# A change to a kernel

A Trainium2 kernel in raw Bass. Each change is traced through the code before it is run; then its result is given, and at the end why.

## The inputs

From the reference program:

~~~python
D_MODEL = 1024
BATCH = 1
SEQ = 512
DEPTH = 2
GRID_W = 64
CTX_LEN = 256
EPS = 1e-6
RET_HEADS = 8
RET_DV = D_MODEL // RET_HEADS
RET_DK = RET_DV // 2
RET_CHUNK = 128
ROPE_BASE = 10000.0
CONF_WIDTH = D_MODEL // 2
CONF_TAPS = 31
HY_WIDTH = D_MODEL // 2
HY_ORDER = 2
HY_SHORT_TAPS = 3
HY_BANDS = 16
HY_EMB = 2 * HY_BANDS + 1
HY_HIDDEN = 64
HY_DECAY_SHORT_PCT = 0.3
HY_DECAY_LONG_PCT = 1.5
HY_DECAY_TARGET = 1e-2
PEER_HEADS = 8
PEER_NKEYS = 128
PEER_EXPERTS = PEER_NKEYS * PEER_NKEYS
PEER_DKEY = D_MODEL // PEER_HEADS
PEER_TOPK = 16
PEER_TOKEN_BLOCK = 128
N_BRANCH = 3
OFF_Q = 0
OFF_K = OFF_Q + RET_HEADS * RET_DK
OFF_V = OFF_K + RET_HEADS * RET_DK
OFF_G = OFF_V + RET_HEADS * RET_DV
OFF_CONF = OFF_G + RET_HEADS * RET_DV
OFF_HY = OFF_CONF + 2 * CONF_WIDTH
OFF_GATE = OFF_HY + (HY_ORDER + 1) * HY_WIDTH
IN_COLS = OFF_GATE + N_BRANCH * D_MODEL
kernel_name = "hybrid_retention_conformer_hyena_peer_dit"
~~~

The reference program's inputs, by name, type and shape:

~~~text
x: float32 [1, 512, 1024]
c: float32 [1, 1024]
ctx: float32 [1, 256, 1024]
c_ctx: float32 [1024]
ada_w: float32 [2, 1024, 6144]
ada_b: float32 [2, 6144]
norm1_g: float32 [2, 1024]
norm2_g: float32 [2, 1024]
w_in: float32 [2, 1024, 8704]
ret_decay_logit: float32 [2, 2, 8]
ret_gn_g: float32 [2, 1024]
w_br_ret: float32 [2, 1024, 1024]
conf_dw_w: float32 [2, 31, 512]
conf_dw_b: float32 [2, 512]
conf_ln_g: float32 [2, 512]
conf_ln_b: float32 [2, 512]
w_br_conf: float32 [2, 512, 1024]
hy_short_w: float32 [2, 3, 1536]
hy_short_b: float32 [2, 1536]
hy_w1: float32 [2, 33, 64]
hy_b1: float32 [2, 64]
hy_freq: float32 [2, 64]
hy_w2: float32 [2, 64, 64]
hy_b2: float32 [2, 64]
hy_w3: float32 [2, 64, 2048]
hy_b3: float32 [2, 2048]
hy_bias: float32 [2, 2, 512]
w_br_hy: float32 [2, 512, 1024]
w_out: float32 [2, 1024, 1024]
peer_wq: float32 [2, 1024, 1024]
peer_keys: float32 [2, 8, 2, 128, 64]
peer_u: float32 [2, 16384, 1024]
peer_v: float32 [2, 16384, 1024]
final_g: float32 [1024]
~~~

## The kernel

This version passes the check below. Parts that the changes do not touch are left out, as marked.

~~~python
import math
from contextlib import ExitStack
import numpy as np
import concourse.bass as bass
from concourse import mybir
F32 = mybir.dt.float32
U32 = mybir.dt.uint32
F32R = mybir.dt.float32r
ALU = mybir.AluOpType
ACT = mybir.ActivationFunctionType
AX = mybir.AxisListType
ds = bass.ds
P = 128
D = 1024
KC = D // P
SEQ, CTX = 512, 256
DEPTH = 2
# ... lines 18 to 26 left out
NMIX, NQ = 92, 8
# ... lines 28 to 37 left out
        self.sem = stack.enter_context(nc.semaphore(name))
        self.base = 0
    def at(self, n):
        return n + self.base
    def add(self, n):
        self.base += n
def build(nc, xT, cT, ctxT, final_g, ada, mix, peer_u, peer_uv, peer_rows, peer_v, par, hw1, hw2, hw3, keys, k_mats, k_rope,
          k_dec, k_decc, k_feat_x, k_feat_c, k_win_x, k_win_c, k_dft_x, k_dft_c, out):
    stack = ExitStack()
    with stack:
        M0 = -(-(14208 + NPAR + 265) // 8) * 8
# ... lines 49 to 51 left out
        ps = stack.enter_context(nc.psum_tensor("psum", [P, 8, 512], F32))
        spec_d = nc.dram_tensor("spec_scratch", (2, 2, P, 4 * 2 * 512), F32, kind="Internal").ap()
        gate_d = nc.dram_tensor("gate_scratch", (NK, P, SEQ), F32, kind="Internal").ap()
        ctx_rows_d = nc.dram_tensor("ctx_rows_scratch", (2, P, D), F32, kind="Internal").ap()
        ctx_ids_d = nc.dram_tensor("ctx_ids_scratch", (2, P, P), U32, kind="Internal").ap()
        ctx_gates_d = nc.dram_tensor("ctx_gates_scratch", (2, P, P), F32, kind="Internal").ap()
# ... lines 58 to 61 left out
        bank_free = new("bank_free")
# ... lines 63 to 65 left out
        pe_a, pe_b = new("pe_first"), new("pe_second")
# ... lines 67 to 83 left out
        ctx_in, ctx_free, ctx_gelu = new("ctx_slots_loaded"), new("ctx_rows_free"), new("ctx_gelu_ready")
        ctx_rows_in = [new(f"ctx_rows_loaded_{k}") for k in range(6)]
# ... lines 86 to 91 left out
        def area(at, *shape):
            n = int(np.prod(shape))
            v = flat(at, n)
            if len(shape) == 2:
                v = v.rearrange("p (a b) -> p a b", b=shape[1])
            if len(shape) == 3:
                v = v.rearrange("p (a b c) -> p a b c", b=shape[1], c=shape[2])
            return v
        T_OF = {"X": SEQ, "C": CTX}
        res_flat = {"X": area(0, 4096), "C": area(4096, 2048)}
        res = {s: v.rearrange("p (a t) -> p a t", t=T_OF[s]) for s, v in res_flat.items()}
# ... lines 103 to 106 left out
        ident, rotate, mean_d, mean_c, mean_h, ones, iota = (mats[:, n, :] for n in range(7))
        pars = area(14208, NPAR)
        o = 14208 + NPAR
        mod = area(o, 48, 2)
# ... lines 111 to 116 stand in the diff
        eps = area(o + 264, 1)
        SEG = {"X": 0, "C": 1}
        def par_of(name):
            a, n = PCOL[name]
            return pars[:, a:a + n]
# ... lines 122 to 129 stand in the diff
            runs.append(("peer", l, 0, 4))
        tables = {"ada": ada, "mix": mix}
        order = [(r, l, n + k) for r, l, n, m in runs for k in range(m)]
# ... lines 133 to 140 left out
        def load_ahead(eng, n):
            at, j = place[0] + 4, 0
            ahead = order[at:at + n]
            while j < len(ahead):
                kind, l, first = ahead[j]
# ... lines 146 to 165 left out
        def pe_linear(pe, first, n, act, T):
            with pe.Fori(0, n // 4) as i:
                for k in range(4):
                    pe.wait_ge(loaded[k].sem, loaded[k].at(16 * i + (4 * first + 16)))
                    pe.wait_ge(bank_free.sem, bank_free.at(4 * i + (first + k + 1)))
# ... lines 171 to 174 left out
        def split_tensor(name, at, *shape):
            return nc.alloc_sbuf_tensor_at(name, [P] + list(shape), F32R, offset=sb_at + 4 * at)
# ... lines 177 to 197 left out
        def skewed(eng, n, prepare, finish, begun, more, unrolled=False):
# ... lines 199 to 214 left out
        def pe_split_linear(pe, hi2, first, n0, n, x, T):
            with pe.Fori(0, n // 4) as i:
                for k in range(4):
                    pe.wait_ge(block_lo.sem, block_lo.at(4 * i + (n0 + k + 1)))
                    pe.wait_ge(bank_free.sem, bank_free.at(4 * i + (first + k + 1)))
# ... lines 220 to 224 left out
        ctx_weight = area(M0 + 38312, P)
        ctx_id = area(M0 + 38160, P).bitcast(U32)
        ctx_gate = area(M0 + 38032, P)
        ctx_h = area(M0 + 37008, D)
        ctx_out = area(8192, D)
        def gather_ctx(pool, table, bufs, first, end, freed=0):
            for q in range(end - first):
                if q >= len(bufs):
                    pool.wait_ge(ctx_free.sem, ctx_free.at(freed + q - len(bufs) + 1))
# ... lines 234 to 254 stand in the diff
        def counted_ctx(bufs, n):
            for k in range(len(bufs)):
                ctx_rows_in[k].add(16 * len(range(k, n, len(bufs))))
            ctx_free.add(n)
# ... lines 259 to 264 left out
        def load_filter_features(sp, s):
            T = T_OF[s]
            k_feat = k_feat_x if s == "X" else k_feat_c
            sp.dma_start(area(M0 + 36096 + (512 if s == "C" else 0), T)[0:EMB, :], k_feat).then_inc(filter_in[0].sem, 16)
        def load_filter_tables(sp, s):
# ... lines 270 to 272 left out
            sp.dma_start(area(M0 + 16512, nt * T_OF[s]), k_dft[0]).then_inc(filter_in[2].sem, 16)
        with nc.Block() as block:
            @block.sync
            def _(sp):
                for k in range(4):
                    sp.dma_start(ring[:, k, :], ada[0, k]).then_inc(loaded[k].sem, 16)
                sp.dma_start(res_flat["X"], xT).then_inc(consts_in.sem, 16)
                sp.dma_start(res_flat["C"], ctxT).then_inc(consts_in.sem, 16)
# ... lines 281 to 289 left out
            def _(act):
                act.wait_ge(consts_in.sem, consts_in.at(80))
                act.activation(cs_sig, cs, ACT.Sigmoid).then_inc(act_a.sem, 1)
            @block.vector
            def _(dve):
                dve.memset(eps, EPS)
                dve.memset(lt[:, 0, :], 0.0).then_inc(bank_free.sem, 4)
                dve.wait_ge(act_a.sem, act_a.at(1))
                dve.tensor_tensor(cs, cs, cs_sig, ALU.mult)
# ... lines 299 to 337 left out
                def _(sp):
                    load_ahead(sp, 48)
                @block.tensor
                def _(pe):
                    with pe.Fori(0, 4) as i:
                        pe_ada(pe, 3 * i)
                @block.scalar
                def _(act):
                    with act.Fori(0, 4) as i:
                        act_ada(act, 3 * i)
                @block.vector
                def _(dve):
                    dve_ada(dve)
# ... lines 351 to 354 left out
                def _(sp):
                    sp.dma_start(pars, par[l]).then_inc(consts_in.sem, 16)
                @block.scalar
                def _(act):
                    act.wait_ge(dve_a.sem, dve_a.at(1))
                    act.activation(lt[:, 1, :], lt[:, 0, :], ACT.Exp).then_inc(act_a.sem, 1)
# ... lines 361 to 397 left out
        def stage_filters(l, s):
# ... lines 399 to 411 left out
            ne = nt // 2
# ... lines 413 to 416 left out
            parts = area(M0, 2, 2, 512)
# ... lines 418 to 426 left out
                def _(sp):
                    if l == 0 and s == "X":
                        load_filter_tables(sp, s)
                    sp.wait_ge(spectrum_made.sem, spectrum_made.at(2 * nt))
                    for o in range(2):
                        sp.dma_start(spec_d[SEG[s], o, :, 0:nt * 1024], flat(a + 3072 + nt * 1024 * o, nt * 1024))\
                          .then_inc(store_done.sem, 16)
                    sp.wait_ge(store_done.sem, store_done.at(32))
# ... lines 435 to 553 left out
        def stage_norm(s, norm, dst, rs):
            T = T_OF[s]
            with nc.Block() as block:
# ... lines 557 to 571 left out
                def _(pe):
                    for kc in range(KC):
                        pe.wait_ge(act_a.sem, act_a.at(kc + 1))
                        last = pe.matmul(ps[:, 7, 0:T], mean_d, dst[:, kc, :], start=kc == 0, stop=kc == KC - 1)
                    last.then_inc(pe_a.sem, 1)
                @block.vector
                def _(dve):
                    dve.wait_ge(root_ready.sem, root_ready.at(1))
                    dve.reciprocal(rs, rs)
                    dve.drain()
                    for kc in range(KC):
                        dve.tensor_tensor(dst[:, kc, :], res[s][:, kc, :], rs, ALU.mult).then_inc(dve_a.sem, 1)
# ... lines 584 to 587 left out
        def places(s):
# ... lines 589 to 604 left out
            m["project_split"] = (split_tensor("pu_hi" + s, r, KC, T), split_tensor("pu_lo" + s, r + 4096, KC, T),
                                  split_tensor("p_ring_hi" + s, r + 8192, 2, 1024))
            m["merge_split"] = (split_tensor("mu_hi" + s, b + 8192, KC, T), split_tensor("mu_lo" + s, b + 12288, KC, T),
                                split_tensor("m_ring_hi" + s, b + 16384, 2, 1024))
            m["branch_split"] = (split_tensor("hc_hi" + s, r + 2048, 4, T), split_tensor("hc_lo" + s, b + 20600, 4, T),
# ... lines 610 to 616 stand in the diff
            off = 0 if full else 4
            tmp = area(m["ret"], 4, T)
            qk, v, g = m["qk"], m["v"], m["g"]
# ... lines 620 to 642 stand in the diff
                    pe_split_linear(pe, hi2, 0, 0, n_qk, (u_hi, u_lo), T)
                    with pe.Fori(0, 2) as i:
                        for k in range(4):
                            pe.wait_ge(loaded[k].sem, loaded[k].at(16 * i + (4 * n_qk + 16)))
                            pe.wait_ge(bank_free.sem, bank_free.at(4 * i + (n_qk + k + 1)))
# ... lines 648 to 655 left out
                def _(act):
                    def rounder(first, n0):
                        return lambda j, k: act_round_block(act, hi2, j + first, n0, k)
                    def sigmoid(first):
                        def finish(i, k):
                            act.wait_ge(blocks_done.sem, blocks_done.at(4 * i + (first + k + 1)))
                            act.wait_ge(bank_free.sem, bank_free.at(4 * i + (first + k + 1)))
                            act.activation(tmp[:, k, :], ps[:, k, 0:T], ACT.Sigmoid).then_inc(gate_ready.sem, 1)
# ... lines 664 to 669 stand in the diff
                        skewed(act, 8, rounder(16, 8), sigmoid(16), False, True)
                        glu = sigmoid(24)
                        skewed(act, 8, rounder(24, 16), lambda i, k: glu(i, k) if k % 2 else None, True, True)
                        skewed(act, 12, rounder(32, 24), nothing, True, False)
                @block.vector
                def _(dve):
                    def rest(n0):
                        return lambda j, k: dve_rest_block(dve, hi2, j + n0, k)
                    def keep_qk(i, k):
                        dve.wait_ge(blocks_done.sem, blocks_done.at(4 * i + (k + 1)))
                        dve.tensor_copy(qk[:, ds(4 * T * i + (off + k) * T, T)], ps[:, k, 0:T]).then_inc(bank_free.sem, 1)
                    def keep_v(i, k):
                        dve.wait_ge(blocks_done.sem, blocks_done.at(4 * i + (n_qk + k + 1)))
                        dve.tensor_copy(v[:, :, ds(4 * P * i + k * P, P)],
                                        ps[:, k, 0:T].rearrange("p (a b) -> p a b", b=P)).then_inc(bank_free.sem, 1)
                    def keep_g(i, k):
                        dve.wait_ge(gate_ready.sem, gate_ready.at(4 * i + (k + 1)))
                        dve.tensor_tensor(g[:, ds(4 * T * i + k * T, T)], ps[:, k, 0:T], tmp[:, k, :], ALU.mult)\
                           .then_inc(bank_free.sem, 1)
                    cp_flat = m["cp"].rearrange("p a b -> p (a b)")
                    cstep = T + 2 * HALF
                    def keep_glu(i, k):
                        if k % 2:
                            dve.wait_ge(gate_ready.sem, gate_ready.at(2 * i + (8 + (k + 1) // 2)))
                            dve.tensor_tensor(cp_flat[:, ds(2 * cstep * i + (k // 2) * cstep + HALF, T)],
# ... lines 695 to 708 stand in the diff
                        dve.tensor_copy(hp_flat[:, ds(4 * hstep * i + k * hstep + 1, T)], ps[:, k, 0:T]).then_inc(bank_free.sem, 1)
# ... lines 710 to 719 stand in the diff
                                keep_v(i, k)
# ... lines 721 to 732 stand in the diff
                        dve.tensor_copy(ctx_v, v)
            if full:
                gate_ready.add(12)
            if beside:
# ... lines 737 to 742 stand in the diff
            block_lo.add(total - 8)
            streamed(total, total)
        def stage_rope(m):
            a = m["rest"]
            cos, sin, t = area(a, 512), area(a + 512, 512), area(a + 1024, 2, 512)
            qk = m["qk"]
            with nc.Block() as block:
                @block.sync
                def _(sp):
                    sp.dma_start(cos, k_rope[0]).then_inc(consts_in.sem, 16)
                    sp.dma_start(sin, k_rope[1]).then_inc(consts_in.sem, 16)
                @block.tensor
                def _(pe):
                    for n in range(8):
                        if n >= 2:
                            pe.wait_ge(dve_a.sem, dve_a.at(n - 1))
                        pe.matmul(ps[:, n % 2, :], rotate, qk[:, n * 512:(n + 1) * 512], start=True, stop=True)\
                          .then_inc(pe_a.sem, 1)
                @block.vector
                def _(dve):
                    dve.wait_ge(consts_in.sem, consts_in.at(32))
                    for n in range(8):
                        x = qk[:, n * 512:(n + 1) * 512]
                        dve.wait_ge(pe_a.sem, pe_a.at(n + 1))
# ... lines 767 to 773 left out
        def stage_retention(s, m):
            T, nt = m["T"], m["nt"]
            own = [("own", j) for j in range(nt)]
            tiles = own + ([("ctx", j) for j in range(2)] if s == "X" else [])
# ... lines 778 to 798 left out
            qk, v, g = m["qk"], m["v"], m["g"]
# ... lines 800 to 809 left out
            with nc.Block() as block:
                @block.sync
                def _(sp):
                    sp.dma_start(lag, k_dec).then_inc(consts_in.sem, 16)
                    sp.dma_start(decc.rearrange("p a b -> p (a b)"), k_decc).then_inc(consts_in.sem, 16)
                @block.scalar
                def _(act):
                    def exponentials(x, c):
                        act.wait_ge(exponents.sem, exponents.at(x + (c + 1)))
                        table = tables[c % 2]
# ... lines 820 to 879 left out
                def _(dve):
# ... lines 881 to 895 left out
                    def end(x, c):
# ... lines 897 to 916 left out
                    def step(x, c):
                        if c % 2 == 0:
                            stage_pair(x, c)
                        table, table_c = tables[c % 2], tables_c[c % 2]
# ... lines 921 to 948 left out
        def stage_conformer(s, m):
# ... lines 950 to 962 left out
            with nc.Block() as block:
                @block.sync
                def _(sp):
                    sp.dma_start(m["fwd"].rearrange("p a b c -> p (a b c)"), m["k_dft"][0]).then_inc(consts_in.sem, 16)
                    load_ahead(sp, 16)
# ... lines 968 to 1014 left out
                def _(dve):
                    def merge(i, k):
                        dve.wait_ge(blocks_done.sem, blocks_done.at(4 * i + (k + 1)))
                        dve.wait_ge(gate_ready.sem, gate_ready.at(2 * i + (k + 1) // 2))
                        dve.tensor_tensor(mg[:, ds(2 * T * i + (k // 2) * T, T)], ps[:, k, 0:T], tmp[:, k - 1, :], ALU.mult)\
                           .then_inc(bank_free.sem, 2)
# ... lines 1021 to 1040 left out
                    dve.wait_ge(pe_a.sem, pe_a.at(1))
# ... lines 1042 to 1057 left out
            pe_a.add(2)
            root_ready.add(1)
            act_a.add(2)
            dve_a.add(3)
# ... lines 1062 to 1069 stand in the diff
            hs = area(a, 12, T)
            sums = [area(a + 6144 + 1024 * ne * odd, ne, 2, 512) for odd in range(2)]
# ... lines 1072 to 1076 left out
            ztm = m["hp_flat"][:, 4096:4096 + nt * 512].rearrange("p (a b) -> p a b", b=512)
            fwd, k_dft = m["fwd"], m["k_dft"]
# ... lines 1079 to 1094 stand in the diff
                        act.wait_ge(pe_a.sem, pe_a.at(u + 1))
                        for b in range(ne):
                            last = act.activation(ztm[:, 2 * b:2 * b + 2, half(u)], ps[:, b, :].rearrange("p (n c) -> p n c", c=256), ACT.Copy)
                        last.then_inc(act_a.sem, 1)
                    def keep_odd(u):
                        for k in range(ne):
                            f = ne * u + k
                            act.wait_ge(pe_b.sem, pe_b.at(f + 1))
# ... lines 1103 to 1110 stand in the diff
                    keep_odd(1)
                    keep(2)
                    keep_odd(2)
                    keep(3)
# ... lines 1115 to 1123 stand in the diff
                    if ne > 1:
                        sp.wait_ge(spectrum_read.sem, spectrum_read.at(1))
                        sp.dma_start(spec[1][1], spec_d[SEG[s], 1, :, 2048:4096]).then_inc(gates_in[0].sem, 16)
                @block.tensor
                def _(pe):
                    def turn(u):
# ... lines 1130 to 1138 left out
                        last.then_inc(pe_a.sem, 1)
# ... lines 1140 to 1176 left out
                    forward(3)
                    inverse(2)
# ... lines 1179 to 1187 stand in the diff
                            dve.wait_ge(gates_in[0].sem, gates_in[0].at(16))
                        if u == 2 and k == 0:
# ... lines 1190 to 1210 left out
                        last = dve.tensor_tensor(sums[1][:, k, :, half(u)], pair[:, 0], pair[:, 1], ALU.subtract)
                        if k == ne - 1:
# ... lines 1213 to 1219 stand in the diff
                            dve.wait_ge(pe_c.sem, pe_c.at(2 * u + c + 1))
                            zc = z[:, at, :]
                            pairs = zc.rearrange("p (m q) -> p m q", q=2)
                            dve.scalar_tensor_tensor(pairs, pairs, bias[:, 4 * o + at:4 * o + at + 1],
# ... lines 1224 to 1267 stand in the diff
            pe_b.add(4 * ne)
            pe_c.add(8)
            act_a.add(4)
            odd_out.add(4 * ne)
            spectrum_read.add(ne - 1)
# ... lines 1273 to 1279 stand in the diff
            part = area(m["rest"] + 8192, 4, T)
# ... lines 1281 to 1292 stand in the diff
                @block.tensor
                def _(pe):
                    def merge_block(i, n):
# ... lines 1296 to 1306 left out
                        if kind < 2:
                            pe.wait_ge(bank_free.sem, bank_free.at(12 * i + (3 * c + 1)))
# ... lines 1309 to 1337 left out
                def _(dve):
                    def merge(i, c):
# ... lines 1340 to 1347 left out
                        dve.tensor_tensor(x, x, part[:, 2 * (c % 2), :], ALU.add).then_inc(bank_free.sem, 3)
# ... lines 1349 to 1352 left out
                    for i in range(2):
                        for n in range(12):
                            if 12 * i + n < 23:
# ... lines 1356 to 1368 stand in the diff
            block_hi.add(24)
            block_lo.add(24)
            streamed(24, 24)
        def stage_linear(s, x, split, evacuate):
            T = T_OF[s]
            x_hi, x_lo, hi2 = split
            with nc.Block() as block:
                @block.sync
                def _(sp):
                    load_ahead(sp, 8)
                @block.tensor
                def _(pe):
                    pe.wait_ge(dve_a.sem, dve_a.at(1))
                    pe_split_linear(pe, hi2, 0, 0, 8, (x_hi, x_lo), T)
                @block.scalar
                def _(act):
                    act_round(act, x, x_hi)
                    skewed(act, 8, lambda j, k: act_round_block(act, hi2, j, 0, k), lambda i, k: None, False, False)
                @block.vector
                def _(dve):
                    def keep(i, k):
                        dve.wait_ge(blocks_done.sem, blocks_done.at(4 * i + (k + 1)))
                        evacuate(dve, i, k).then_inc(bank_free.sem, 1)
                    dve_rest(dve, x, x_hi, x_lo, 0)
                    skewed(dve, 8, lambda j, k: dve_rest_block(dve, hi2, j, k), keep, False, False)
# ... lines 1394 to 1399 left out
        def stage_out(s, m):
            T = T_OF[s]
            def add(dve, i, k):
                x = res_flat[s][:, ds(4 * T * i + k * T, T)]
                gate = mod_flat[:, ds(8 * i + (2 * (16 + k) + SEG[s]), 1)]
                return dve.scalar_tensor_tensor(x, ps[:, k, 0:T], gate, x, ALU.mult, ALU.add)
# ... lines 1406 to 1420 stand in the diff
        gate_half = [area(M0 + 12288 + 8192 * h, NK, 64) for h in range(2)]
# ... lines 1422 to 1435 left out
        def stage_select(l, s, with_ada):
# ... lines 1437 to 1440 left out
            CHUNKS = 32
# ... lines 1442 to 1468 left out
            with nc.Block() as block:
# ... lines 1470 to 1536 left out
                def _(act):
# ... lines 1538 to 1551 left out
                    def keep(t, n):
# ... lines 1553 to 1578 left out
                def _(dve):
                    def hots(t, first, end):
                        if t < 0 or t >= dense:
                            return
                        if t == dense - 1:
                            first, end = (min(CHUNKS, -(-3 * n // 2)) for n in (first, end))
# ... lines 1585 to 1698 left out
                        dve.tensor_scalar(row_id[0] if s == "X" else ctx_ids[t], row_f, float(l * NK * P), None, ALU.add)
# ... lines 1700 to 1725 left out
        o_rows = [area(M0 + 21248 + 1024 * g, D) for g in range(2)]
# ... lines 1727 to 1736 left out
                def _(pe):
                    for t in range(2):
                        for kc in range(KC):
                            last = pe.transpose(ps[:, 2 * t + kc // 4, (kc % 4) * P:(kc % 4 + 1) * P], x[:, kc, P * t:P * t + P], ident)
                        last.then_inc(pe_a.sem, 1)
                @block.scalar
                def _(act):
                    for t in range(2):
                        act.wait_ge(pe_a.sem, pe_a.at(t + 1))
                        act.activation(ctx_turned[:, t, :], ps[:, 2 * t:2 * t + 2, :].rearrange("p a b -> p (a b)"), ACT.Copy)\
                           .then_inc(act_a.sem, 1)
                @block.sync
                def _(sp):
                    for t in range(2):
                        sp.dma_start(ctx_ids_d[t], ctx_ids[t]).then_inc(store_done.sem, 16)
                        sp.dma_start(ctx_gates_d[t], ctx_gates[t]).then_inc(store_done.sem, 16)
                    for t in range(2):
                        sp.wait_ge(act_a.sem, act_a.at(t + 1))
                        sp.dma_start(ctx_rows_d[t], ctx_turned[:, t, :]).then_inc(store_done.sem, 16)
                    sp.wait_ge(store_done.sem, store_done.at(96))
# ... lines 1757 to 1764 left out
                    def _(sp):
                        sp.dma_start(row_id[1], ctx_ids_d[0]).then_inc(ctx_in.sem, 16)
                        sp.dma_start(gate_in, ctx_gates_d[0]).then_inc(ctx_in.sem, 16)
                        for half in range(2):
                            sp.wait_ge(gate_stored[half].sem, gate_stored[half].at(0))
                        sp.dma_start(h_rows[1], ctx_rows_d[0]).then_inc(ctx_in.sem, 16)
                        sp.wait_ge(ctx_in.sem, ctx_in.at(48))
                @block.scalar
                def _(act):
                    for kc in range(KC):
                        act.activation(h_hi[:, kc, :], ht["X"][:, kc, 0:TD], ACT.Copy).then_inc(act_a.sem, 1)
                    for half in range(2):
                        act.wait_ge(gate_stored[half].sem, gate_stored[half].at(0))
                    act.wait_ge(pe_a.sem, pe_a.at(1))
                    act.activation(h_rows[0], ps[:, 0:2, :].rearrange("p a b -> p (a b)"), ACT.Copy)
                @block.tensor
                def _(pe):
                    for kc in range(KC):
                        last = pe.transpose(ps[:, kc // 4, (kc % 4) * P:(kc % 4 + 1) * P], ht["X"][:, kc, TD:SEQ], ident)
                    last.then_inc(pe_a.sem, 1)
# ... lines 1785 to 1796 left out
                        dve.tensor_tensor(h_lo[:, kc, :], ht["X"][:, kc, 0:TD], h_hi[:, kc, :].bitcast(F32), ALU.subtract)
# ... lines 1798 to 1801 left out
        def stage_experts(l):
# ... lines 1803 to 1819 left out
            with nc.Block() as block:
# ... lines 1821 to 1852 left out
                def _(pool):
                    for q in range(NK * G):
                        if q >= NBUF:
                            pool.wait_ge(rows_free.sem, rows_free.at(q - NBUF + 1))
                        pool.indirect_dma_start(rows[q % NBUF], None, peer_uv,
                                                bass.IndirectOffsetOnAxis(ap=row_id[q % G][:, q // G:q // G + 1], axis=0))\
                            .then_inc(rows_in[q % NBUF].sem, 16)
# ... lines 1860 to 1928 left out
                def _(dve):
# ... lines 1930 to 1950 left out
                    def dots(b, k):
# ... lines 1952 to 1958 left out
                    def add_rows(b, k):
# ... lines 1960 to 1964 left out
                        for g in range(G):
                            dve.scalar_tensor_tensor(o_rows[g], rows[row_of(k, g)][:, D:2 * D], slot_w[:, G * k + g:G * k + g + 1],
                                                     o_rows[g], ALU.mult, ALU.add).then_inc(rows_free.sem, 1)
# ... lines 1968 to 1994 left out
            rows_free.add(NK * G)
# ... lines 1996 to 2002 stand in the diff
                    def _(sp):
                        load_filter_weights(sp, l + 1)
                        load_filter_features(sp, "X")
                        load_filter_tables(sp, "X")
                @block.scalar
                def _(act):
                    for q in range(DENSE):
                        act.activation(dense_rows[q], ps[:, 2 * q:2 * q + 2, :].rearrange("p a b -> p (a b)"), ACT.Copy)\
                           .then_inc(act_a.sem, 1)
                @block.tensor
                def _(pe):
                    pe.wait_ge(act_a.sem, act_a.at(DENSE))
                    for n, (s, tiles) in enumerate(parts):
                        for kc in range(KC):
                            if n > 0:
                                pe.wait_ge(dve_a.sem, dve_a.at(KC * (n - 1) + kc + 1))
                            for t, x in enumerate(tiles):
                                last = pe.transpose(ps[:, kc, t * P:(t + 1) * P], x[:, kc * P:(kc + 1) * P], ident)
                            last.then_inc(pe_a.sem, 1)
                @block.vector
                def _(dve):
# ... lines 2024 to 2035 stand in the diff
                T = T_OF[s]
                return dve.tensor_copy(qp[:, ds(4 * T * i + k * T, T)], ps[:, k, 0:T])
            stage_linear(s, ht[s], query_split[s], keep)
# ... lines 2039 to 2044 left out
        for l in range(DEPTH):
            last = l == DEPTH - 1
            stage_modulation(l)
            if not last:
                stage_filters(l, "C")
            stage_filters(l, "X")
            if not last:
# ... lines 2052 to 2061 stand in the diff
        m = both["X"]
        stage_norm("X", 2, m["u"], area(m["rest"], SEQ))
        with nc.Block() as block:
            @block.sync
            def _(sp):
                sp.dma_start(out, m["u"].rearrange("p a b -> p (a b)")).then_inc(store_done.sem, 16)
                sp.wait_ge(store_done.sem, store_done.at(16))
# ... lines 2069 to 2115 left out
def kernel(x, c, ctx, c_ctx, ada_w, ada_b, norm1_g, norm2_g, w_in, ret_decay_logit, ret_gn_g, w_br_ret, conf_dw_w,
# ... lines 2117 to 2122 left out
    mix, par, keys = [], [], []
    for l in range(DEPTH):
# ... lines 2125 to 2143 left out
        parts = dict(n1=_chunks(norm1_g[l]), n2=_chunks(norm2_g[l]), ada_b=_chunks(ada_b[l]), gn=_chunks(ret_gn_g[l]),
                     cdw=cdw, cdb=_chunks(conf_dw_b[l]), clg=_chunks(conf_ln_g[l]), clb=_chunks(conf_ln_b[l]),
                     hsw=hsw, hsb=_chunks(hy_short_b[l]), hbias=hb, logit=logit, mlp=mlp)
        par.append(np.concatenate([parts[n] for n in _cols], 1))
# ... lines 2148 to 2174 left out
~~~

## The check

Each version is built for the chip and then run in the instruction-level simulator with its race detector on. The run must end, and the outputs must be finite and agree with the reference within bounds. A version can fail by a data race, a semaphore race, a deadlock, NaN or inf, wrong values, a read of memory that it has not written, or a refusal by the build. The simulator fills memory that was never written with NaN and refuses most reads of bytes that still belong to an earlier tile.

## Change 1, to the kernel above

~~~diff
--- before.py
+++ after.py
@@ -111,6 +111,7 @@
         amp = area(o + 96, 4, 8)
         cs = area(o + 128, 8, 2)
         cs_sig = area(o + 144, 8, 2)
+        late_gate = area(o + 144, 8)
         lg = area(o + 160, 16)
         lt = area(o + 176, 5, 16)
         fin_g = area(o + 256, 8)
@@ -122,8 +123,10 @@
         runs = []
         runs.append(("ada", 0, 0, 48))
         for l in range(DEPTH):
-            runs += [("mix", l, 0, NMIX), ("mix", l, NMIX, NQ)] if l == 0 else [("mix", l, 4, 12)]
-            runs.append(("mix", l, 0, NMIX))
+            if l == 0:
+                runs += [("mix", l, 0, NMIX), ("mix", l, NMIX, NQ), ("mix", l, 0, NMIX)]
+            else:
+                runs += [("mix", l, 0, 44), ("mix", l, 4, 12), ("mix", l, 44, NMIX - 44)]
             runs.append(("mix", l, NMIX, NQ))
             if l < DEPTH - 1:
                 runs.append(("ada", l + 1, 0, 48))
@@ -234,21 +237,20 @@
                 pool.indirect_dma_start(bufs[q % len(bufs)], None, table,
                                         bass.IndirectOffsetOnAxis(ap=ctx_id[:, first + q:first + q + 1], axis=0))\
                     .then_inc(ctx_rows_in[q % len(bufs)].sem, 16)
-        def ctx_dots(dve, bufs, first, end, start=0, turns=0):
+        def rows_landed(dve, bufs, start, q, before):
+            k = (q - start) % len(bufs)
+            turns = (q - start) // len(bufs) + 1 + len(range(k, start, len(before or bufs)))
+            dve.wait_ge(ctx_rows_in[k].sem, ctx_rows_in[k].at(16 * turns))
+            return bufs[k]
+        def ctx_dots(dve, bufs, start, first, end, before=None):
             for q in range(first, end):
-                n = q - start
-                k = n % len(bufs)
-                dve.wait_ge(ctx_rows_in[k].sem, ctx_rows_in[k].at(16 * (turns + n // len(bufs) + 1)))
-                dve.tensor_tensor_reduce(bufs[k], bufs[k], ctx_h, 1.0, 0.0, ALU.mult, ALU.add, ctx_weight[:, q:q + 1])\
-                   .then_inc(ctx_free.sem, 1)
-        def ctx_adds(dve, bufs, start, first, end):
+                x = rows_landed(dve, bufs, start, q, before)
+                dve.tensor_tensor_reduce(x, x, ctx_h, 1.0, 0.0, ALU.mult, ALU.add, ctx_weight[:, q:q + 1]).then_inc(ctx_free.sem, 1)
+        def ctx_adds(dve, bufs, start, first, end, before=None):
             for q in range(first, end):
-                n = q - start
-                k = n % len(bufs)
-                dve.wait_ge(ctx_rows_in[k].sem, ctx_rows_in[k].at(16 * (n // len(bufs) + 1)))
+                x = rows_landed(dve, bufs, start, q, before)
                 dve.drain()
-                dve.scalar_tensor_tensor(ctx_out, bufs[k], ctx_weight[:, q:q + 1], ctx_out, ALU.mult, ALU.add)\
-                   .then_inc(ctx_free.sem, 1)
+                dve.scalar_tensor_tensor(ctx_out, x, ctx_weight[:, q:q + 1], ctx_out, ALU.mult, ALU.add).then_inc(ctx_free.sem, 1)
         def shares(total, parts, first=0):
             at = [first + total * n // parts for n in range(parts + 1)]
             return list(zip(at, at[1:]))
@@ -610,7 +612,11 @@
                                  split_tensor("z_hi" + s, r + 4096, 4, T), split_tensor("z_lo" + s, b + 22648, 4, T))
             return m
         both = {s: places(s) for s in ("C", "X")}
-        def stage_project(s, m, full, beside=False):
+        r = both["X"]["rest"]
+        late_ctx = dict(both["C"], u=area(r, 8, CTX), qk=area(r + 8192, 8 * CTX), rest=r + 10240, v=area(M0 + 18552, 2, 1024),
+                        project_split=(split_tensor("pu_hi_late", r + 2048, KC, CTX), split_tensor("pu_lo_late", r + 4096, KC, CTX),
+                                       split_tensor("p_ring_hi_late", r + 6144, 2, 1024)))
+        def stage_project(s, m, full, beside=None):
             T, nt = m["T"], m["nt"]
             n_qk = 8 if full else 4
             total = 44 if full else 12
@@ -620,23 +626,29 @@
             u_hi, u_lo, hi2 = m["project_split"]
             bufs = [area(M0 + 20600 + 1024 * k, D) for k in range(6)]
             late = [area(m["ret"] + 1024 * k, D) for k in range(2)]
-            LATE = 14
+            if beside == "adds":
+                late = [area(6144, D), area(7168, D)] + late
+            table = peer_v if beside == "adds" else peer_rows
+            LATE = 30 if beside == "adds" else 14
             EARLY = P - LATE
-            dots_of = shares(24, 8) + shares(40, 8, 24) + shares(24, 8, 64) + shares(EARLY - 88, 8, 88) + shares(LATE, 12, EARLY)
+            parts_of = shares(24, 8) + shares(40, 8, 24) + shares(24, 8, 64) + shares(EARLY - 88, 8, 88) + shares(LATE, 12, EARLY)
             with nc.Block() as block:
                 @block.sync
                 def _(sp):
                     if beside:
                         sp.dma_start(ctx_id, ctx_ids_d[1]).then_inc(ctx_in.sem, 16)
-                        sp.dma_start(ctx_h, ctx_rows_d[1]).then_inc(ctx_in.sem, 16)
+                        if beside == "adds":
+                            sp.dma_start(ctx_gate, ctx_gates_d[1]).then_inc(ctx_in.sem, 16)
+                        else:
+                            sp.dma_start(ctx_h, ctx_rows_d[1]).then_inc(ctx_in.sem, 16)
                     load_ahead(sp, total)
                 if beside:
                     @block.gpsimd
                     def _(pool):
                         pool.wait_ge(ctx_in.sem, ctx_in.at(32))
-                        gather_ctx(pool, peer_rows, bufs, 0, EARLY)
+                        gather_ctx(pool, table, bufs, 0, EARLY)
                         pool.wait_ge(bank_free.sem, bank_free.at(32 + 4))
-                        gather_ctx(pool, peer_rows, late, EARLY, P, EARLY)
+                        gather_ctx(pool, table, late, EARLY, P, EARLY)
                 @block.tensor
                 def _(pe):
                     pe.wait_ge(dve_a.sem, dve_a.at(1))
@@ -664,6 +676,8 @@
                         return finish
                     def nothing(i, k):
                         pass
+                    if beside == "adds":
+                        act.activation(ctx_weight, ctx_weight, ACT.Gelu_apprx_tanh).then_inc(ctx_gelu.sem, 1)
                     act_round(act, m["u"], u_hi)
                     skewed(act, n_qk, rounder(0, 0), nothing, False, False)
                     if full:
@@ -695,14 +709,15 @@
                                               ps[:, k - 1, 0:T], tmp[:, k, :], ALU.mult).then_inc(bank_free.sem, 2)
                     hp_flat = m["hp"].rearrange("p a b -> p (a b)")
                     hstep = T + 2
-                    def with_dots(keep, first):
+                    def with_ctx(keep, first):
                         def finish(i, k):
                             keep(i, k)
-                            at, end = dots_of[first + 4 * i + k]
+                            at, end = parts_of[first + 4 * i + k]
+                            work = ctx_adds if beside == "adds" else ctx_dots
                             if first < 32:
-                                ctx_dots(dve, bufs, at, end)
+                                work(dve, bufs, 0, at, end)
                             else:
-                                ctx_dots(dve, late, at, end, EARLY, EARLY // len(bufs))
+                                work(dve, late, EARLY, at, end, bufs)
                         return finish if beside else keep
                     def keep_hp(i, k):
                         dve.wait_ge(blocks_done.sem, blocks_done.at(4 * i + (32 + k + 1)))
@@ -710,10 +725,15 @@
                     dve_rest(dve, m["u"], u_hi, u_lo, 0)
                     if beside:
                         dve.wait_ge(ctx_in.sem, ctx_in.at(32))
-                    skewed(dve, n_qk, rest(0), with_dots(keep_qk, 0), False, False, beside)
+                    if beside == "adds":
+                        dve.memset(ctx_out, 0.0)
+                        dve.wait_ge(ctx_gelu.sem, ctx_gelu.at(1))
+                        dve.tensor_tensor(ctx_weight, ctx_weight, ctx_gate, ALU.mult)
+                        dve.drain()
+                    skewed(dve, n_qk, rest(0), with_ctx(keep_qk, 0), False, False, beside)
                     if beside:
                         for n in range(8):
-                            with_dots(keep_v, 8)(n // 4, n % 4)
+                            with_ctx(keep_v, 8)(n // 4, n % 4)
                     else:
                         with dve.Fori(0, 2) as i:
                             for k in range(4):
@@ -721,12 +741,12 @@
                     if full:
                         dve.memset(m["cp"][:, :, 0:HALF], 0.0)
                         dve.memset(m["cp"][:, :, HALF + T:], 0.0)
-                        skewed(dve, 8, rest(8), with_dots(keep_g, 16), False, True, beside)
-                        skewed(dve, 8, rest(16), with_dots(keep_glu, 24), True, True, beside)
+                        skewed(dve, 8, rest(8), with_ctx(keep_g, 16), False, True, beside)
+                        skewed(dve, 8, rest(16), with_ctx(keep_glu, 24), True, True, beside)
                         dve.drain()
                         dve.memset(m["hp"][:, :, 0:1], 0.0)
                         dve.memset(m["hp"][:, :, T + 1:], 0.0)
-                        skewed(dve, 12, rest(24), with_dots(keep_hp, 32), True, False, beside)
+                        skewed(dve, 12, rest(24), with_ctx(keep_hp, 32), True, False, beside)
                     if s == "C":
                         dve.drain()
                         dve.tensor_copy(ctx_k, qk[:, 4 * T:8 * T].rearrange("p (a b) -> p a b", b=T))
@@ -737,6 +757,8 @@
                 ctx_in.add(32)
                 counted_ctx(bufs, EARLY)
                 counted_ctx(late, LATE)
+            if beside == "adds":
+                ctx_gelu.add(1)
             act_a.add(KC)
             dve_a.add(1)
             block_hi.add(total - 8)
@@ -1062,8 +1084,7 @@
             gate_ready.add(8)
             short_begun.add(1)
             streamed(16, 16)
-        HYENA_ADDS = 54
-        def stage_hyena(s, m, beside=False):
+        def stage_hyena(s, m):
             T, nt = m["T"], m["nt"]
             ne, K2 = nt // 2, T // 2
             a = m["rest"]
@@ -1079,16 +1100,9 @@
             inv = area(M0 + 12288, ne, 4, K2)
             bias = par_of("hbias")
             z = hs[:, 0:4, :]
-            bufs = [area(6144, D), area(7168, D), area(M0 + 17408, D), area(M0 + 15360, D)]
-            adds_of = shares(HYENA_ADDS, 18)
             def half(u):
                 return slice(256 * (u % 2), 256 * (u % 2) + 256)
             with nc.Block() as block:
-                if beside:
-                    @block.gpsimd
-                    def _(pool):
-                        pool.wait_ge(ctx_in.sem, ctx_in.at(32))
-                        gather_ctx(pool, peer_v, bufs, 0, HYENA_ADDS)
                 @block.scalar
                 def _(act):
                     def keep(u):
@@ -1103,8 +1117,6 @@
                             if f >= 2:
                                 act.wait_ge(dve_b.sem, dve_b.at(f - 1))
                             act.activation(odd_s[:, f % 2], ps[:, 5 + 2 * (f % 2), :].rearrange("p (r c) -> p r c", r=2), ACT.Copy)                               .then_inc(odd_out.sem, 1)
-                    if beside:
-                        act.activation(ctx_weight, ctx_weight, ACT.Gelu_apprx_tanh).then_inc(ctx_gelu.sem, 1)
                     keep(0)
                     keep(1)
                     keep_odd(0)
@@ -1115,9 +1127,6 @@
                     keep_odd(3)
                 @block.sync
                 def _(sp):
-                    if beside:
-                        sp.dma_start(ctx_id, ctx_ids_d[1]).then_inc(ctx_in.sem, 16)
-                        sp.dma_start(ctx_gate, ctx_gates_d[1]).then_inc(ctx_in.sem, 16)
                     sp.dma_start(m["hp_flat"][:, 0:nt * 1024], spec_d[SEG[s], 0, :, 0:nt * 1024]).then_inc(gates_in[0].sem, 16)
                     sp.dma_start(inv.rearrange("p a b c -> p (a b c)"), k_dft[1]).then_inc(consts_in.sem, 16)
                     sp.dma_start(spec[1][0], spec_d[SEG[s], 1, :, 0:2048]).then_inc(gates_in[1].sem, 16)
@@ -1179,9 +1188,6 @@
                     inverse(3)
                 @block.vector
                 def _(dve):
-                    def adds(n):
-                        if beside:
-                            ctx_adds(dve, bufs, 0, *adds_of[n])
                     def combine(u, k):
                         f = ne * u + k
                         if u == 0 and k == 0:
@@ -1213,7 +1219,7 @@
                             last.then_inc(dve_c.sem, 1)
                         elif u == 1:
                             last.then_inc(spectrum_read.sem, 1)
-                    def finish(u, first):
+                    def finish(u):
                         o = u // 2
                         for c in range(2):
                             at = 2 * (u % 2) + c
@@ -1224,44 +1230,14 @@
                                                      ps[:, 2 + c, 0:T].rearrange("p (q m) -> p m q", q=2), ALU.mult, ALU.add)
                             dve.drain()
                             dve.tensor_tensor(zc, zc, hs[:, 4 * o + 4 + at, :], ALU.mult).then_inc(hyena_out.sem, 1)
-                            adds(first + c)
-                    if beside:
-                        dve.memset(ctx_out, 0.0)
-                        dve.wait_ge(ctx_in.sem, ctx_in.at(32))
-                        dve.wait_ge(ctx_gelu.sem, ctx_gelu.at(1))
-                        dve.tensor_tensor(ctx_weight, ctx_weight, ctx_gate, ALU.mult)
-                        dve.drain()
-                    adds(0)
-                    combine(0, 0)
-                    adds(1)
-                    if ne > 1:
-                        combine(0, 1)
-                        adds(2)
-                    combine(1, 0)
-                    adds(3)
-                    finish(0, 4)
-                    if ne > 1:
-                        combine(1, 1)
-                        adds(6)
-                    combine(2, 0)
-                    adds(7)
-                    finish(1, 8)
-                    if ne > 1:
-                        combine(2, 1)
-                        adds(10)
-                    combine(3, 0)
-                    adds(11)
-                    finish(2, 12)
-                    if ne > 1:
-                        combine(3, 1)
-                        adds(14)
-                    adds(15)
-                    finish(3, 16)
+                    for u in range(4):
+                        combine(u, 0)
+                        if u > 0:
+                            finish(u - 1)
+                        if ne > 1:
+                            combine(u, 1)
+                    finish(3)
             consts_in.add(16)
-            if beside:
-                ctx_in.add(32)
-                ctx_gelu.add(1)
-                counted_ctx(bufs, HYENA_ADDS)
             gates_in[0].add(16 * ne)
             gates_in[1].add(16)
             pe_a.add(4)
@@ -1273,7 +1249,7 @@
             dve_b.add(4 * ne)
             dve_c.add(4)
             hyena_out.add(8)
-        def stage_merge_others(s, m, beside=False):
+        def stage_merge_others(s, m):
             T = m["T"]
             z = area(m["rest"], 12, T)[:, 0:4, :]
             tmp = area(m["rest"] + 6144, 4, T)
@@ -1281,12 +1257,7 @@
             mg = m["merged"].rearrange("p a t -> p (a t)")
             u_hi, u_lo, hi2 = m["merge_split"]
             hc_hi, hc_lo, z_hi, z_lo = m["branch_split"]
-            bufs = [area(6144, D), area(7168, D), area(M0 + 24696, D), area(M0 + 25720, D)]
             with nc.Block() as block:
-                if beside:
-                    @block.gpsimd
-                    def _(pool):
-                        gather_ctx(pool, peer_v, bufs, HYENA_ADDS, P)
                 @block.sync
                 def _(sp):
                     load_ahead(sp, 24)
@@ -1356,13 +1327,6 @@
                                 dve_rest_block(dve, hi2, 12 * i, n + 1)
                             if n % 3 == 2:
                                 merge(i, n // 3)
-                            if beside:
-                                at = HYENA_ADDS + 3 * (12 * i + n)
-                                ctx_adds(dve, bufs, HYENA_ADDS, at, at + 3)
-                    if beside:
-                        ctx_adds(dve, bufs, HYENA_ADDS, HYENA_ADDS + 72, P)
-            if beside:
-                counted_ctx(bufs, P - HYENA_ADDS)
             gate_ready.add(16)
             act_a.add(16)
             dve_a.add(3)
@@ -1406,15 +1370,19 @@
             stage_linear(s, m["merged"], m["merge_split"], add)
         def mixer(l, s):
             m = both[s]
-            beside = s == "X" and l < DEPTH - 1
+            beside = None if s == "C" else "dots" if l < DEPTH - 1 else "adds"
             stage_norm(s, 0, m["u"], area(m["rest"], T_OF[s]))
             stage_project(s, m, True, beside)
+            if beside == "adds":
+                stage_merge_ctx()
+                stage_norm("C", 0, late_ctx["u"], area(late_ctx["rest"], CTX))
+                stage_project("C", late_ctx, False)
             if s == "X":
                 stage_rope(m)
             stage_retention(s, m)
             stage_conformer(s, m)
-            stage_hyena(s, m, beside)
-            stage_merge_others(s, m, beside)
+            stage_hyena(s, m)
+            stage_merge_others(s, m)
             stage_out(s, m)
         TOK = SEQ + CTX
         ht = {"X": area(M0, KC, SEQ), "C": area(M0 + 4096, KC, CTX)}
@@ -1996,7 +1964,7 @@
         def stage_merge_experts(l):
             parts = [("X", dense_rows + o_rows[0:1])]
             if l < DEPTH - 1:
-                parts.append(("C", [o_rows[1], ctx_out]))
+                parts.append(("C", [o_rows[1]]))
             with nc.Block() as block:
                 if l < DEPTH - 1:
                     @block.sync
@@ -2024,12 +1992,27 @@
                     for n, (s, tiles) in enumerate(parts):
                         for kc in range(KC):
                             dve.wait_ge(pe_a.sem, pe_a.at(KC * n + kc + 1))
-                            x = res[s][:, kc, :]
-                            dve.scalar_tensor_tensor(x, ps[:, kc, 0:T_OF[s]], mod[:, 40 + kc, SEG[s]:SEG[s] + 1], x,
+                            x = res[s][:, kc, 0:P * len(tiles)]
+                            dve.scalar_tensor_tensor(x, ps[:, kc, 0:P * len(tiles)], mod[:, 40 + kc, SEG[s]:SEG[s] + 1], x,
                                                      ALU.mult, ALU.add).then_inc(dve_a.sem, 1)
+                    if l < DEPTH - 1:
+                        dve.tensor_copy(late_gate, mod[:, 40:48, SEG["C"]])
             act_a.add(DENSE)
             pe_a.add(KC * len(parts))
             dve_a.add(KC * len(parts))
+        def stage_merge_ctx():
+            with nc.Block() as block:
+                @block.tensor
+                def _(pe):
+                    for kc in range(KC):
+                        pe.transpose(ps[:, kc, 0:P], ctx_out[:, kc * P:(kc + 1) * P], ident).then_inc(pe_a.sem, 1)
+                @block.vector
+                def _(dve):
+                    for kc in range(KC):
+                        dve.wait_ge(pe_a.sem, pe_a.at(kc + 1))
+                        x = res["C"][:, kc, P:CTX]
+                        dve.scalar_tensor_tensor(x, ps[:, kc, 0:P], late_gate[:, kc:kc + 1], x, ALU.mult, ALU.add)
+            pe_a.add(KC)
         def choose(l, s):
             stage_norm(s, 1, ht[s], area(small, T_OF[s]))
             def keep(dve, i, k):
@@ -2052,10 +2035,6 @@
                 mixer(l, "C")
                 choose(l, "C")
                 stage_park()
-            else:
-                m = both["C"]
-                stage_norm("C", 0, m["u"], area(m["rest"], CTX))
-                stage_project("C", m, False)
             mixer(l, "X")
             choose(l, "X")
             experts(l)
~~~

### Trace

1. Hunks in order.
- `late_gate` is 8 floats over `cs_sig`.
- `runs` for layer 1 becomes blocks 0–43, 4–15, 44–91.
- `rows_landed` replaces the wait arithmetic of `ctx_dots` and `ctx_adds`.
- `late_ctx` gives the late context projection places in X's `rest` area, with `v` at `M0 + 18552`.
- `stage_project` takes `beside` of "dots" or "adds": table, `late`, LATE 30, loads of `ctx_gate`, a Gelu on ScalarE, a memset of `ctx_out`.
- `ctx_gelu.add(1)` moves there.
- Hyena and merge_others lose the gathers, adds and their counts.
- `mixer` runs `stage_merge_ctx`, a norm and a short projection after X's projection in layer 1.
- `stage_merge_experts` merges one context tile and saves `late_gate`; `stage_merge_ctx` is new; the main loop loses the early context projection.

2. Does `late_gate` clobber a live value? `cs_sig` is written by the opening Sigmoid and read by `dve.tensor_tensor(cs, cs, cs_sig, ALU.mult)`. No later printed line reads it. `late_gate` is written by DVE from `mod[:, 40:48, 1]` in layer 0 before modulation of layer 1 rewrites `mod`, and ends at o+152, below `lg`. It is an SBUF strided copy, which is legal. Closed.

3. Weight order: layer 1's X projection takes 44 blocks, the short one `total = 12` starting at block 4 (past the four q blocks), then conformer 16, merge 24, out 8, which is 48 = 92 − 44. Every run is a multiple of 4, so the ring slots stay aligned. The run matches the new `mixer` order.

4. Memory of the late projection. `u` r..r+2048, hi to r+4096, lo to r+6144, ring to r+8192, `qk` to r+10240, `rs` at r+10240 for 256. These do not overlap one another, and X's projection has finished with its split there. Whether `M0 + 18552` to 20600 is idle in X's layout depends on lines 589–604, which are left out. `tensor_copy(ctx_v, v)` reads it inside the same stage.

5. `ctx_out`, and `late` at 6144 and 7168. The three cover 6144–9216 with no mutual overlap. The context keys and values of this layer are written only by the later short projection, after `stage_merge_ctx` has read `ctx_out`. The order in `mixer` closes this.

6. `ctx_weight` at `M0 + 38312` must now live from layer 0's X projection through `choose`, `experts` and the filters to layer 1. The printed areas reach at most `M0 + 36608` (filter features) or `M0 + 28672` (`gate_half`). The expert row buffers are left out, so this stays an open risk and no finding.

7. The start of "adds". ScalarE runs Gelu and increments `ctx_gelu`; DVE waits `ctx_gelu.at(1)` and `ctx_in.at(32)`, multiplies and drains. `ctx_gate` comes under the same 32. Gelu waits for nothing from DVE, so no cycle arises, and `ctx_gelu.add(1)` matches.

8. Shares for "adds": LATE 30, EARLY 98. Parts: 24 over 8, 40 over 8, 24 over 8, 10 over 8 from 88, and 30 over 12 from 98. That is 44 parts, one per block. The fourth group has bounds 88, 89, 90, 91, 93, 94, 95, 96, 98, so part 31 is rows 96 and 97.

9. Wait values. Early row q uses semaphore q % 6 with turn q // 6 + 1: row 0 waits 16, row 50 (k = 2) waits 144, row 96 (k = 0) waits 272, row 97 (k = 1) waits 272. The late row n-th (q − 98) uses k = n % 4, with 17 earlier turns for k = 0, 1 and 16 for k = 2, 3. Row 98 waits 288 on semaphore 0, row 100 waits 272 on semaphore 2, row 127 (n = 29, k = 1) waits 16·(8 + 17) = 400. Totals agree with `counted_ctx`. The counts are right.

10. Can an early and a late gather be in flight on one semaphore together? Pool issues the early rows, then `pool.wait_ge(bank_free.sem, bank_free.at(32 + 4))`, then late rows 98 to 101 with no `ctx_free` wait, since `q >= len(bufs)` is false for the first four. The 36 is the opening 4 plus 32 evacuations: 8 + 8 + 8, and 8 from the glu blocks, two at a time. The last two come from `keep_glu(1, 3)`.

11. In `with_ctx`, `finish` calls `keep(i, k)` first, and only then `work(dve, bufs, 0, at, end)` with part 31. So `bank_free` reaches 36 while DVE has not yet waited for rows 96 and 97. Row 96 was issued once `ctx_free` passed 91, and nothing else Pool waits on shows that it landed. Pool may therefore issue row 98 with `ctx_rows_in[0]` and row 99 with `ctx_rows_in[1]` while rows 96 and 97 still fly on those same two.

12. DVE then waits `ctx_rows_in[0]` ≥ 272 for row 96. Up to 256 came from rows 0 to 90; the last 16 can be partly row 98's increments. The Trainium skill's DMA page states that a copy's semaphore is raised by up to 16 engines finishing independently, that two DMAs in flight on one semaphore can pass a wait before the earlier has landed, and that descriptors on one queue do not order completion. Being on one Pool queue closes nothing.

13. Does the "dots" form have the same gap? There LATE is 14 and EARLY 114; the fourth group is 26 over 8, part 31 is rows 110–113, on k = 2, 3, 4, 5. The late list has two buffers, k = 0 and 1, whose last early rows 108 and 109 belong to part 30, already waited for before `keep_glu(1, 3)`. So no semaphore is shared in flight. With 98 and four late buffers, k = 0 and 1 collide. The fault is new with "adds".

14. Remaining places. `stage_merge_ctx`: eight transposes into eight banks, DVE reading bank kc after `pe_a.at(kc + 1)`; the columns are the second context tile, with layer 0's gate. `stage_merge_experts`: X has four tiles, 512 columns, C one tile, `0:P`; waits are unchanged in number. Hyena's loop `combine(u, 0)`, `finish(u - 1)`, `combine(u, 1)` keeps the former order, 0,0 / 0,1 / 1,0 / finish 0 / 1,1. Both sides of the removed counters went together.

15. Weighing. The unordered pair of rows 96/98 and 97/99 on `ctx_rows_in[0]` and `[1]` exists on every schedule as an ordering gap, whether or not the timing shows it, and a race detector looks for exactly such a gap. Stale row data would be only its consequence. The survival of `ctx_weight` and the idle place of the late `v` rest on unseen lines and rank below. The forecast is a semaphore race in layer 1's X projection.

Verdict before the run: it fails with a semaphore race (chance of passing: 27 in 100).

### Result

The version failed with a semaphore race.

~~~text
SemaphoreRace: Pool (I-16401) increments semaphore 154:ctx_rows_loaded_0 from 688 to 704 and is not ordered after DVE (I-17542)'s wait for it >= 688, which can be met by Pool (I-16393) (incremented it to 688) and also by this update: on hardware the wait may pass after either.
~~~

## Trying a fix

Steps 10 to 12 found it. Layer 0 leaves ctx_rows_in[0] at 304 + 112 = 416, so DVE's wait for 688 is row 96's 272; Pool's I-16393 is row 96 and I-16401, 688 to 704, is row 98. Pool must learn that the EARLY rows have been consumed.

~~~diff
--- before.py
+++ after.py
@@ -649,4 +649,5 @@
                         gather_ctx(pool, table, bufs, 0, EARLY)
                         pool.wait_ge(bank_free.sem, bank_free.at(32 + 4))
+                        pool.wait_ge(ctx_free.sem, ctx_free.at(EARLY))
                         gather_ctx(pool, table, late, EARLY, P, EARLY)
                 @block.tensor
~~~

DVE raises ctx_free for row 97 only after its waits for rows 96 and 97, so every late gather now follows all early waits, on all shared semaphores and in both forms. No cycle arises: parts 0 to 31 need no late row. No total changes, and later ctx_free increments come after this wait's counted ones. What remains is a hidden second fault, likely in the survival of ctx_weight or the places of the late projection, which rest on left-out lines. Chance of passing: 77 in 100.

The patched version passed the check.

The run bears out that the late gathers were missing an order; it was in the simulator, as the patched version was not run on a chip. The patch is a cure: in "adds" the wait for 98 increments gives that order. In "dots" it gives up an overlap that was already safe, since Pool now also waits for rows 110 to 113, which share no semaphore with a late row. The places of `ctx_weight` and the late projection, a guess at left-out lines, raised no fault.

## Why change 1 failed

The message reports that row 98's update is not ordered after the wait for row 96 and can also meet it. The DMA page gives the reason: up to 16 engines finish independently, so with two DMAs in flight on one semaphore a wait can pass early. Before the change Hyena's and the merge's gathers ran in blocks of their own, and in "dots" part 31 used buffers 2 to 5 against the late list's 0 and 1. By that page a chip could read an early row's buffer before it lands; not run.

The trace in hindsight. The forecast was right. Steps 10 to 12 decided it.

Step 6 is false in "the printed areas reach at most `M0 + 36608`": `ctx_id`, 128 words at `M0 + 38160`, ends at `M0 + 38288`, still below 38312. That step, step 4's late `v` and step 5's unprinted place for context keys and values rested on left-out lines. The patched version leaves those places alone and passes, which settles them for the simulator.

The second pair, rows 97 and 99 on `ctx_rows_in[1]`, is real by the same count; the patched version's wait on `ctx_free` orders it too.

To carry over. When a set of DMA semaphores passes from one buffer list to another, check each semaphore that both lists use. Where the consumer waits for the first list's last row on it by itself, as DVE does here, the second list's first gather on it must come after that wait, or after that row's own increments. An evacuation issued just before that wait gives neither order.
